# A change to a kernel

A Trainium2 kernel in raw Bass. Each change is traced through the code before it is run; then its result is given, and at the end why.

## The inputs

From the reference program:

~~~python
D_MODEL = 2048
BATCH = 1
SEQ = 256
DEPTH = 2
HEAD_DIM = 64
DIFF_HEADS = 8
DIFF_QK = 2 * DIFF_HEADS * HEAD_DIM
DIFF_V_DIM = 2 * HEAD_DIM
DIFF_V = DIFF_HEADS * DIFF_V_DIM
Q_BLOCK = 128
SWA_Q_HEADS = 16
SWA_KV_HEADS = 2
SWA_GROUP = SWA_Q_HEADS // SWA_KV_HEADS
SWA_WINDOW = 128
SWA_BLOCK = 128
SWA_Q = SWA_Q_HEADS * HEAD_DIM
SWA_KV = SWA_KV_HEADS * HEAD_DIM
EVEN_SPLITS = [DIFF_QK, DIFF_QK, DIFF_V, SWA_Q, SWA_KV, SWA_KV]
EVEN_IN = sum(EVEN_SPLITS)
MIX_WIDTH = DIFF_V + SWA_Q
LRU_WIDTH = D_MODEL
LRU_BLOCKS = 8
LRU_BLOCK_DIM = LRU_WIDTH // LRU_BLOCKS
CONV_WIDTH = 4
LRU_C = 8.0
D_FF = 4 * D_MODEL
N_EVEN = (DEPTH + 1) // 2
N_ODD = DEPTH // 2
EPS = 1e-6
DEPTH_2 = 1
ATTN_WIDTH = D_MODEL // 2
SSM_WIDTH = D_MODEL - ATTN_WIDTH
HEAD_DIM_2 = 128
N_HEADS = ATTN_WIDTH // HEAD_DIM_2
ROT_DIM = HEAD_DIM_2 // 4
ROPE_THETA = 500000.0
DILATED_PATTERNS = ((128, 1), (512, 4), (2048, 16))
ATT_BLOCK = 128
SSM_GROUP = 16
SSM_STATE = 64
DT_MIN = 1e-3
def setup_inputs(seed=0):
    out = dict(first_inputs(seed))
    for name, value in second_inputs(seed + 1).items():
        if name != "x":
            out[name + "_2"] = value
    return out
def setup_inputs(seed=0):
    import zlib
    import numpy as np
    out = dict(_drawn_inputs(seed))
    spreads = {}
    factors = {'even_sinks': 3.428,
     'odd_gate_b': 8.0,
     'norm1_g_2': 8.0,
     'a_re_2': 64.0,
     'a_im_2': 57.04,
     'log_dt_2': 64.0,
     'b_re_2': 64.0,
     'b_im_2': 64.0,
     'c_re_2': 64.0,
     'c_im_2': 64.0,
     'b_glu_2': 28.19,
     'norm2_g_2': 7.657,
     'final_g_2': 7.766}
    for name, (base, spread) in spreads.items():
        noise = np.random.default_rng([zlib.crc32(name.encode()), seed]).standard_normal(out[name].shape)
        drawn = base * np.exp(spread * noise) if base else spread * noise
        out[name] = __import__('jax').numpy.asarray(drawn.astype(out[name].dtype))
    for name, factor in factors.items():
        out[name] = (out[name] * factor).astype(out[name].dtype)
    return out
~~~

## The kernel

This version passes the check below. Parts that the changes do not touch are left out, as marked.

~~~python
from collections import namedtuple
from contextlib import ExitStack, contextmanager
import math
import numpy as np
import concourse.bass as bass
from concourse import mybir
F32 = mybir.dt.float32
F32R = mybir.dt.float32r
ALU = mybir.AluOpType
ACT = mybir.ActivationFunctionType
AX_X = mybir.AxisListType.X
P = 128
SEQ = 256
M = SEQ // P
D = 2048
KT = D // P
CH = 512
KU = 2
UNIT = KU * CH
NCH = D // CH
RAW_SLOTS, RING, AHEAD = 6, 5, 3
# ... lines 22 to 26 left out
HALF = SEQ // 2
# ... lines 28 to 32 left out
C_ARE, C_AIM, C_LDT = 256, 288, 320
# ... lines 34 to 37 left out
SEMAPHORES = {
# ... lines 39 to 54 left out
    "unit_used": "tensor: the products with a unit are done, its hi and lo slots are free",
    "half_used": "tensor: the products of a chunk's first token tile are done",
    "half_free_act": "scalar has read a chunk's first token tile out of PSUM",
    "half_free_dve": "vector has read a chunk's first token tile out of PSUM",
    "psum_free_act": "scalar has read a chunk out of its PSUM pair",
    "psum_free_dve": "vector has read a chunk out of its PSUM pair",
    "staged": "vector: a chunk is staged for its turn (squared, gelu or rotary applied)",
# ... lines 62 to 67 stand in the diff
    "rs_ready": "vector: its reciprocal, the stage's rms factors",
    "gain_loaded0": "an even chunk of a gain is on all partitions (16 a chunk)",
    "gain_loaded1": "the same for an odd chunk",
    "gain_used": "vector: it is multiplied in",
    "x_ready": "vector: a chunk of the residual stream (of a token tile, in a lead with a norm) is up to date",
# ... lines 73 to 166 left out
Pending = namedtuple("Pending", "kind ps to width")
class Tally:
    def __init__(self):
        self.n, self.turn, self.stride, self.evacuated_by = {}, None, {}, None
    def add(self, name, k=1):
        self.n[name] = self.n.get(name, 0) + k
        return self.at(name)
    def any(self, name, back=0):
        return self.n.get(name, 0) > back
    def at(self, name, back=0):
        value = self.n.get(name, 0) - back
        return value if self.turn is None or not self.stride.get(name) else self.turn * self.stride[name] + value
    @contextmanager
    def loop(self, turn, trips, **stride):
        before = dict(self.n)
        self.turn, self.stride = turn, stride
        yield
        self.turn, self.stride = None, {}
# ... lines 185 to 188 left out
def build(nc, i, out):
# ... lines 190 to 200 left out
    with ExitStack() as ctx:
        base = 18688
        K = 1024
        def at(name, offset, shape, dt=F32):
            return nc.alloc_sbuf_tensor_at(name, [P] + shape, dt, offset=base + int(offset * K))
        raw = at("raw", 0, [RAW_SLOTS, UNIT])
# ... lines 207 to 212 stand in the diff
        col = at("col", 168, [3 * P])
# ... lines 214 to 251 left out
        pair = [ctx.enter_context(nc.psum_tensor(f"pair{k}", [P, M, CH], F32)) for k in range(2)]
        turn_ps = ctx.enter_context(nc.psum_tensor("turn_ps", [P, 4, SEQ], F32))
        misc_ps = ctx.enter_context(nc.psum_tensor("misc_ps", [P, 2, CH], F32))
        scratch_b = nc.dram_tensor("scratch_b", (8, P, 4 * P), F32).ap()
        scratch_c = nc.dram_tensor("scratch_c", (8, P, 5 * P), F32).ap()
        scratch_r = nc.dram_tensor("scratch_r", (8, P, 8 * HALF), F32).ap()
        sems = {name: ctx.enter_context(nc.semaphore(name)) for name in SEMAPHORES}
        SS, SSX, TOT, ROOT, RPOST, RS, LAM = 0, 8, 16, 18, 20, 22, 24
# ... lines 260 to 265 stand in the diff
        BU, Y_LAST, GLU, OUT_SSM, OUT_ATT = 13, 61, 64, 72, 88
        ITEMS = [(pr, m) for pr in range(4) for m in range(M)]
# ... lines 268 to 292 left out
        def batch_step(slot, after):
            for b, (_, end, _) in enumerate(BATCHES):
                k = 16 + 2 * end - 1
                if FIRST + 2 * k + (k >= 24) + 5 + after == slot:
                    return b
            return None
# ... lines 299 to 308 stand in the diff
                self.eng, self.T = eng, Tally()
            @contextmanager
            def loop(self, trips, **stride):
                with self.eng.Fori(0, trips) as turn:
                    with self.T.loop(turn, trips, **stride):
                        yield turn
            def nothing(self, *_, **__):
# ... lines 316 to 322 stand in the diff
                return 4 if prev.kind == "rope" or prev.kind == "gelu" == kind else min(3, units - 2)
            def lead_psum(self, k):
                if k % 3 == 0:
                    return [turn_ps[:, 2 * h].rearrange("p (k s) -> p k s", s=P) for h in range(2)]
                ps = (pair[1], misc_ps)[k % 3 - 1]
                return [ps[:, h, 0:SEQ].rearrange("p (k s) -> p k s", s=P) for h in range(2)]
            def late_psum(self, p, plain=False):
                if plain and p == 2:
                    return [turn_ps[:, 2 * h:2 * h + 2] for h in range(2)]
                ps = (pair[1], misc_ps, None, pair[1])[p] if plain else (pair[1], misc_ps)[p - 2]
                return [ps[:, h].rearrange("p (k s) -> p k s", s=SEQ) for h in range(2)]
            HALF = {"psum_free_act": "half_free_act", "psum_free_dve": "half_free_dve"}
# ... lines 335 to 337 left out
        class Sync(Program):
            def setup(self):
# ... lines 340 to 356 left out
                ):
                    sp.dma_start(dst, src).then_inc(sems["loaded"], 16)
# ... lines 359 to 373 left out
            def unit(self, src, width=CH):
                u = self.T.n.get("unit", 0)
                if self.T.turn is not None or u >= RAW_SLOTS:
                    self.eng.wait_ge(sems["lo_ready"], self.T.at("unit", RAW_SLOTS - 1))
                dst = raw[:, u % RAW_SLOTS].rearrange("p (t n) -> p t n", n=width)
                self.eng.dma_start(dst, src).then_inc(sems[f"raw{u % RAW_SLOTS}"], 16)
                self.T.add("unit")
            def chunk(self, kind, w, units=8, width=CH, lead=None, slot=None, prep=None, **_):
                src, t0, col0 = w
                if lead and lead.kind == "post":
                    self.T.add("x_ready", len(TILES))
                cols = slice(col0, col0 + width) if isinstance(col0, int) else bass.ds(col0, width)
                for j in range(units):
                    if self.preloaded:
                        self.preloaded -= 1
                        continue
                    each = UNIT // width
                    k = each * j
                    tiles = slice(t0 + k, t0 + k + each) if isinstance(t0, int) else bass.ds(t0 + k, each)
                    self.unit(src[:, tiles, cols], width)
                    if prep is not None:
                        self.prepare(prep, j)
                    if slot is not None:
                        self.mix_at(slot + j)
# ... lines 398 to 470 left out
            def final(self):
                for m in range(M):
                    for who, n in (("out_ready_act", 0), ("out_ready_dve", 3), ("out_ready_act", 1), ("out_ready_dve", 2)):
                        self.eng.wait_ge(sems[who], self.T.add(who))
                        cols = slice(n * CH, (n + 1) * CH)
                        self.eng.dma_start(out_v[:, m, cols], acc[:, m, cols]).then_inc(sems["stored"], 16)
                self.eng.wait_ge(sems["stored"], 16 * 4 * M)
        class Scalar(Program):
# ... lines 479 to 492 left out
            def conv(self):
# ... lines 494 to 498 left out
                if T.turn is not None or u >= RING:
                    self.eng.wait_ge(sems["unit_used"], T.at("unit", RING - 1))
                nc.scalar.activation(hi[:, r], raw[:, slot], ACT.Copy).then_inc(sems["hi_ready"], 1)
                T.add("unit")
            def evac(self, kind, ps, m, dst=None, width=CH):
# ... lines 504 to 508 left out
                if by == "psum_free_act":
                    if m == 0:
                        self.eng.wait_ge(sems["turned"], T.at("turned"))
                        if kind == "gelu":
                            self.eng.wait_ge(sems["staged"], T.at("staged"))
                        self.eng.wait_ge(sems["half_used"], T.at("half_used"))
# ... lines 515 to 520 stand in the diff
                        for c in range(2):
                            a = nc.scalar.activation(stg[:, m, P + 64 * c:P + 64 * c + 64],
# ... lines 523 to 529 stand in the diff
                if kind == "gelu":
                    self.eng.wait_ge(sems[by], T.at(by))
                    nc.scalar.activation(tmp[:], stg[:], ACT.Square).then_inc(sems["gelu_a"], 1)
                    T.add("gelu_a")
                if kind in ("relu2", "rope"):
                    T.add("staged")
            def gelu_finish(self):
                T = self.T
                self.eng.wait_ge(sems["gelu_b"], T.add("gelu_b"))
                nc.scalar.activation(tmp[:], tmp[:], ACT.Tanh, scale=GELU_3 / 2).then_inc(sems["gelu_a"], 1)
                T.add("gelu_a")
                T.add("staged")
            def square_sums(self, n):
                self.eng.wait_ge(sems["psum_free_dve"], self.T.at("psum_free_dve"))
# ... lines 544 to 549 left out
            def split(self, to):
                T = self.T
                T.add("turned")
                if to[0] == "conv":
                    self.eng.wait_ge(sems["turned"], T.at("turned"))
                    self.eng.wait_ge(sems["split_done"], T.at("split_done"))
# ... lines 556 to 562 left out
                elif to[0] in ("plain", "halves"):
                    self.eng.wait_ge(sems["turned"], T.at("turned"))
# ... lines 565 to 569 left out
                    a.then_inc(sems["split_done"], 1)
                elif to[0] is not None:
                    self.eng.wait_ge(sems["turned"], T.at("turned"))
                    nc.scalar.activation(to[0], turn_ps[:], ACT.Copy).then_inc(sems["split_hi"], 1)
                    T.add("split_hi")
                T.add("split_done")
            def split_conv(self, to):
                T, done = self.T, "conv_done" if to[0] == "conv" else "lru_z"
                self.eng.wait_ge(sems[done], T.add(done))
                nc.scalar.activation(ht_h[:, to[1]:to[1] + 4], conv_o[:], ACT.Copy, scale=1.0 if to[0] == "conv" else 0.5
                                     ).then_inc(sems["split_hi"], 1)
                T.add("split_hi")
            def chunk(self, kind, w, units=8, width=CH, prev=None, lead=None, to=None, dst=None, n=0, ss=True,
                      more=False, final=False, gate=None, lru=None, constant=False, slot=None, slot1=None, prep=None, bank=0,
                      stage=None, tail=False, parts=(), xlead=None, **_):
                T, ps = self.T, pair[bank]
                T.add("pe", units)
                if lead and lead.kind != "plain":
# ... lines 588 to 591 left out
                    self.evac(kind, ps, 0, dst, width)
                    self.conv()
# ... lines 594 to 600 stand in the diff
                            self.evac(kind, ps, 0, dst, width)
                        self.conv()
# ... lines 603 to 624 left out
                        if j == 3 and final and n < NCH - 1:
                            for k in ((0, 1) if n == 0 else (n + 1,)):
# ... lines 627 to 632 stand in the diff
                            self.gelu_finish()
                        if j == 2 and constant:
                            self.lru_constant()
                        if j in (1, 2) and gate is not None:
                            self.gate(gate, j - 1)
                        if j == 4 and lru is not None:
# ... lines 639 to 644 stand in the diff
                if tail:
                    nc.scalar.activation(unused, eps_col, ACT.Sqrt)
                    return
                if final:
# ... lines 649 to 656 stand in the diff
                if q % 2:
                    self.eng.wait_ge(sems["staged"], self.T.at("staged"))
                nc.scalar.dma_start(gains[q % 2], src.partition_broadcast(P)).then_inc(sems[f"gain_loaded{q % 2}"], 16)
            def lead(self, lead):
# ... lines 661 to 663 left out
                if lead.kind in ("first", "plain"):
                    self.root(D)
                    self.eng.wait_ge(sems["rs_ready"], self.T.add("rs_ready"))
            def post_lead(self, lead):
# ... lines 668 to 691 left out
                self.eng.wait_ge(sems["rs_ready"], T.add("rs_ready"))
            def out_square(self, m):
                T, free = self.T, ("half_free_dve", "psum_free_dve")[m]
                self.eng.wait_ge(sems[free], T.at(free))
# ... lines 696 to 707 left out
                self.eng.wait_ge(sems["psum_free_dve"], self.T.at("psum_free_dve"))
# ... lines 709 to 717 left out
                    self.eng.wait_ge(sems["turned"], T.add("turned"))
# ... lines 719 to 722 left out
                    a.then_inc(sems["split_hi"], 1)
# ... lines 724 to 733 left out
                    self.eng.wait_ge(sems["turned"], T.add("turned"))
# ... lines 735 to 738 left out
                    a.then_inc(sems["split_hi"], 1)
# ... lines 740 to 749 left out
                self.eng.wait_ge(sems["turned"], T.add("turned"))
# ... lines 751 to 758 left out
                    a.then_inc(sems["split_hi"], 1)
# ... lines 760 to 762 left out
                    self.eng.wait_ge(sems["psum_free_dve"], T.at("psum_free_dve", 3 - n))
# ... lines 764 to 784 left out
            def gate(self, c, g):
                T, ps = self.T, (pair[1], misc_ps)[g]
                self.eng.wait_ge(sems["unit_used"], self.gates_done - 1 + g)
# ... lines 788 to 871 left out
                self.eng.wait_ge(sems["unit_used"], self.T.at("pe"))
# ... lines 873 to 976 left out
                self.eng.wait_ge(sems["unit_used"], self.glu_base + 4 * half + 4)
# ... lines 978 to 1017 left out
                    self.eng.wait_ge(sems["rs_ready"], T.add("rs_ready"))
# ... lines 1019 to 1021 left out
        class Vector(Program):
# ... lines 1023 to 1037 left out
            def conv(self):
# ... lines 1039 to 1042 left out
                self.eng.wait_ge(sems["hi_ready"], T.at("unit", -1))
                nc.vector.tensor_tensor(lo[:, r], raw[:, slot], hi[:, r].bitcast(F32),
                                        ALU.subtract).then_inc(sems["lo_ready"], 1)
                T.add("unit")
            def evac(self, kind, ps, m, dst=None, width=CH, pe=None):
# ... lines 1048 to 1052 left out
                if by == "psum_free_act":
                    if m == 0:
                        return
                    if kind == "relu2":
                        self.eng.wait_ge(sems[by], T.at(by))
                        nc.vector.tensor_tensor(stg[:], stg[:], stg[:], ALU.mult).then_inc(sems["staged"], 1)
# ... lines 1059 to 1067 left out
                if m == 0:
                    if kind == "up":
                        self.eng.wait_ge(sems["psum_free_act"], T.at("psum_free_act"))
                    self.eng.wait_ge(sems["half_used"], T.at("half_used"))
                else:
# ... lines 1073 to 1078 stand in the diff
                    a = nc.vector.tensor_tensor(dst[:, m], ps[:, m], dst[:, m], ALU.add)
                a.then_inc(sems[by if m else self.HALF[by]], 1)
            def gelu_finish(self):
                T = self.T
                self.eng.wait_ge(sems["gelu_a"], T.add("gelu_a"))
                nc.vector.scalar_tensor_tensor(stg[:], tmp[:], 1.0, stg[:], ALU.add, ALU.mult).then_inc(sems["staged"], 1)
                T.add("staged")
            def rope(self):
# ... lines 1087 to 1093 left out
                ins.then_inc(sems["dve_step"], 1)
                self.eng.wait_ge(sems["dve_step"], self.T.add("dve_step"))
                nc.vector.tensor_tensor(x1, q[:, 0], q[:, 1], ALU.subtract)
                ins = nc.vector.tensor_tensor(x2, q[:, 2], q[:, 3], ALU.add)
                ins.then_inc(sems["staged"], 1)
                self.T.add("staged")
            def split(self, to):
# ... lines 1101 to 1104 left out
                if to[0] == "lru":
                    self.eng.wait_ge(sems["turned"], T.at("turned"))
# ... lines 1107 to 1115 left out
                if to[0] is None:
                    self.eng.wait_ge(sems["turned"], T.at("turned"))
                    a = nc.vector.tensor_copy(to[1], turn_ps[:, 0:to[1].shape[1]])
                else:
# ... lines 1120 to 1125 stand in the diff
                if j:
                    self.eng.wait_ge(sems["dve_step"], T.n["tap_at"])
# ... lines 1128 to 1135 left out
                    a.then_inc(sems["dve_step"], 1)
# ... lines 1137 to 1141 left out
            def split_conv(self, to):
                T, kind, t0 = self.T, *to
                self.eng.wait_ge(sems["split_hi"], T.add("split_hi"))
# ... lines 1145 to 1149 left out
                a.then_inc(sems["split_done"], 1)
            def chunk(self, kind, w, units=8, width=CH, prev=None, lead=None, to=None, dst=None, n=0, ss=True,
                      more=False, final=False, gate=None, lru=None, constant=False, slot=None, slot1=None, bank=0,
                      stage=None, tail=False, parts=(), xlead=None, **_):
                T, ps = self.T, pair[bank]
                T.add("pe", units)
                if lead and lead.kind != "plain":
# ... lines 1157 to 1160 left out
                    self.evac(kind, ps, 0, dst, width)
                    self.conv()
# ... lines 1163 to 1169 stand in the diff
                            if at_j == j and what == "split":
                                self.late_lo(xlead, p, True)
                        if lead and j == units - 3:
                            self.eng.wait_ge(sems["squared"], T.add("squared", 4))
                            self.norm_factor(SSX, RS, "rs_ready")
# ... lines 1175 to 1180 left out
                        if j == (0 if units == 4 else 3) and stage is not None and n:
# ... lines 1182 to 1187 stand in the diff
                            self.split_conv(prev.to)
# ... lines 1189 to 1194 left out
                        if j == 5 and lru is not None:
# ... lines 1196 to 1201 stand in the diff
                    return
# ... lines 1203 to 1209 stand in the diff
                self.lo_part(lead, 0)
# ... lines 1211 to 1219 left out
            def post_lead(self, lead):
# ... lines 1221 to 1249 left out
                halves = st(SSX, 8).rearrange("p (m n) -> p m n", m=M)[:, :, 0:2]
                nc.vector.tensor_reduce(st(TOT, M), halves, AX_X, ALU.add).then_inc(sems["tot_ready"], 1)
                T.add("tot_ready")
# ... lines 1253 to 1259 stand in the diff
                self.eng.wait_ge(sems["squared"], T.add("squared"))
# ... lines 1261 to 1265 left out
                nc.vector.reciprocal(st(RPOST + m), st(ROOT + m)).then_inc(sems["dve_step"], 1)
                self.eng.wait_ge(sems["dve_step"], T.add("dve_step"))
            def apply_gain(self, n):
                T, cols = self.T, slice(n * CH, (n + 1) * CH)
# ... lines 1270 to 1282 left out
            def tile_lo(self, lead, p, m):
                T, src, tok = self.T, self.lead_psum(TILES.index((p, m))), slice(m * P, (m + 1) * P)
                T.add("turned", 2)
                for h in range(2):
                    self.eng.wait_ge(sems["split_hi"], T.add("split_hi"))
# ... lines 1288 to 1292 left out
                    a.then_inc(sems["split_done"], 1)
# ... lines 1294 to 1305 left out
                    ins.then_inc(sems["dve_step"], 1)
                    self.eng.wait_ge(sems["dve_step"], T.add("dve_step"))
            def residual(self, p, m):
                T, cols = self.T, slice(p * CH, (p + 1) * CH)
# ... lines 1310 to 1319 left out
                    self.eng.wait_ge(sems["split_hi"], T.add("split_hi"))
# ... lines 1321 to 1325 left out
                    a.then_inc(sems["split_done"], 1)
# ... lines 1327 to 1332 left out
                    self.eng.wait_ge(sems["split_hi"], T.add("split_hi"))
# ... lines 1334 to 1342 left out
                    a.then_inc(sems["split_done"], 1)
# ... lines 1344 to 1348 left out
                nc.vector.tensor_scalar(z[2], lam, -1.0, None, ALU.mult).then_inc(sems["dve_step"], 1)
                self.eng.wait_ge(sems["dve_step"], T.add("dve_step"))
# ... lines 1351 to 1353 left out
                nc.vector.tensor_scalar(z[3], z[1], 2.0, None, ALU.add).then_inc(sems["dve_step"], 1)
                self.eng.wait_ge(sems["dve_step"], T.add("dve_step"))
                nc.vector.reciprocal(z[4], z[3]).then_inc(sems["dve_step"], 1)
                self.eng.wait_ge(sems["dve_step"], T.add("dve_step"))
                nc.vector.tensor_tensor(z[3], z[1], z[4], ALU.mult).then_inc(sems["dve_step"], 1)
                self.eng.wait_ge(sems["dve_step"], T.add("dve_step"))
                nc.vector.tensor_tensor(z[4], z[3], z[3], ALU.mult).then_inc(sems["dve_step"], 1)
                self.eng.wait_ge(sems["dve_step"], T.add("dve_step"))
                nc.vector.tensor_scalar(z[5], z[4], 1.0 / 17, None, ALU.mult).then_inc(sems["dve_step"], 1)
                self.eng.wait_ge(sems["dve_step"], T.add("dve_step"))
                for odd in (15, 13, 11, 9, 7, 5, 3):
                    ins = nc.vector.scalar_tensor_tensor(z[5], z[5], 1.0 / odd, z[4], ALU.add, ALU.mult)
                    ins.then_inc(sems["dve_step"], 1)
                    self.eng.wait_ge(sems["dve_step"], T.add("dve_step"))
                nc.vector.scalar_tensor_tensor(z[5], z[5], 1.0, z[3], ALU.add, ALU.mult).then_inc(sems["dve_step"], 1)
                self.eng.wait_ge(sems["dve_step"], T.add("dve_step"))
                nc.vector.tensor_scalar(z[6], lam, 0.0, 8.0, ALU.min, ALU.mult).then_inc(sems["dve_step"], 1)
                self.eng.wait_ge(sems["dve_step"], T.add("dve_step"))
# ... lines 1372 to 1400 left out
                                                   ).then_inc(sems["dve_step"], 1)
                    self.eng.wait_ge(sems["dve_step"], self.T.add("dve_step"))
# ... lines 1403 to 1422 left out
                a.then_inc(sems["dve_step"], 1)
                self.eng.wait_ge(sems["dve_step"], T.add("dve_step"))
                nc.vector.tensor_reduce(st(LAMS, 2), probs[:, 0, :, 0:64], AX_X, ALU.add).then_inc(sems["lam_dot"], 1)
                nc.vector.tensor_scalar(subg[:], subg[:], 1.0 - LAMBDA_INIT, None, ALU.mult)
                nc.vector.tensor_scalar(nsink, sink[:], -1.0, None, ALU.mult).then_inc(sems["dve_step"], 1)
                self.eng.wait_ge(sems["dve_step"], T.add("dve_step"))
# ... lines 1429 to 1438 left out
                    mk.unsqueeze(1).to_broadcast([P, 2, keys]), ALU.mult, ALU.add).then_inc(sems["dve_step"], 1)
                self.eng.wait_ge(sems["dve_step"], T.add("dve_step"))
                a = nc.vector.tensor_reduce(st(MAXN + q, 2), scores[:, b, :, 0:keys], AX_X, ALU.max, negate=True)
                if kind == "window":
                    a.then_inc(sems["dve_step"], 1)
                    self.eng.wait_ge(sems["dve_step"], T.add("dve_step"))
# ... lines 1445 to 1452 left out
                                            ALU.add).then_inc(sems["dve_step"], 1)
                    self.eng.wait_ge(sems["dve_step"], T.add("dve_step"))
# ... lines 1455 to 1457 left out
                    nc.vector.reciprocal(st(r, 2), st(SUMS + q, 2)).then_inc(sems["dve_step"], 1)
                    self.eng.wait_ge(sems["dve_step"], T.add("dve_step"))
                    nc.vector.tensor_scalar(pb, sc[:, 0], st(r), None, ALU.mult)
                    nc.vector.tensor_tensor(st(r + 1), st(r + 1), st(LAM), ALU.mult).then_inc(sems["dve_step"], 1)
                    self.eng.wait_ge(sems["dve_step"], T.add("dve_step"))
# ... lines 1463 to 1686 left out
            def gained(self, n):
                T, cols = self.T, slice(n * CH, (n + 1) * CH)
# ... lines 1689 to 1713 left out
        class Tensor(Program):
# ... lines 1715 to 1722 left out
            def unit(self, x, ps, t0, first, last, width, tokens=(0, 1)):
                T, each, (xh, xl) = self.T, UNIT // width, x
                r = T.n.get("unit", 0) % RING
                if 0 in tokens:
                    self.eng.wait_ge(sems["lo_ready"], T.at("unit", -1))
# ... lines 1728 to 1736 left out
                if 1 in tokens:
                    mm.then_inc(sems["unit_used"], 1)
# ... lines 1739 to 1741 left out
            def pair_free(self):
                T, last = self.T, self.last_by
                for name in ("psum_free_act", "psum_free_dve"):
                    if name == last:
                        self.eng.wait_ge(sems[self.HALF[name]], T.at(self.HALF[name]))
                    elif T.any(name):
                        self.eng.wait_ge(sems[name], T.at(name))
            def other_half_free(self):
                if self.last_by:
                    self.eng.wait_ge(sems[self.last_by], self.T.at(self.last_by))
            last_by = None
            def turn(self, prev):
                self.eng.wait_ge(sems[self.STAGED[prev.kind]], self.T.at(self.STAGED[prev.kind]))
                self.eng.wait_ge(sems["split_done"], self.T.at("split_done"))
                tiles = prev.to[2] if len(prev.to) > 2 else 4
                for k in range(tiles):
                    for m in range(M):
                        a = nc.tensor.transpose(turn_ps[:, k, m * P:(m + 1) * P], stg[:, m, k * P:(k + 1) * P],
                                                ident[:])
                a.then_inc(sems["turned"], 1)
                self.T.add("turned")
                self.T.add("split_done")
# ... lines 1764 to 1769 stand in the diff
                    self.pair_free()
                if prep == 8:
# ... lines 1772 to 1777 left out
                end = 4 if tail else 2
# ... lines 1779 to 1781 left out
                for group in groups:
                    whole = len(group) == 1
                    for m in range(1 if whole else M):
                        if m and 0 in group:
                            self.other_half_free()
# ... lines 1787 to 1793 stand in the diff
                                if (m, j) in ((0, 3), (1, 0)):
# ... lines 1795 to 1802 left out
                            self.unit(x, ps, self.tile(x_tiles, width, j), j == 0, j == units - 1, width,
# ... lines 1804 to 1829 left out
                self.last_by = self.BY[kind]
                T.add(self.last_by)
# ... lines 1832 to 1837 stand in the diff
            def turn_x(self, p):
# ... lines 1839 to 1841 left out
                self.eng.wait_ge(sems["psum_free_dve"], T.at("psum_free_dve"))
# ... lines 1843 to 1845 left out
                for h in range(2):
# ... lines 1847 to 1850 left out
                    a.then_inc(sems["turned"], 1)
                T.add("turned", 2)
                T.add("split_done", 2)
            def turn_late(self, p):
# ... lines 1855 to 1858 left out
                for h in range(2):
# ... lines 1860 to 1863 left out
                    a.then_inc(sems["turned"], 1)
# ... lines 1865 to 1923 left out
            def gates(self, c):
# ... lines 1925 to 1928 left out
                for g in range(2):
                    ps, r = (pair[1], misc_ps)[g], T.n["unit"] % RING
# ... lines 1931 to 1956 left out
            def head_scores(self, k):
# ... lines 1958 to 1963 left out
                for s in range(2):
                    half = slice(64 * s, 64 * s + 64)
# ... lines 1966 to 2125 left out
            def glu(self, prev):
                T = self.T
                for half in range(2):
# ... lines 2129 to 2133 left out
                    for kk in range(4):
# ... lines 2135 to 2139 left out
                        for e in range(4):
                            cols = slice(e * P, (e + 1) * P)
                            for k in range(KU):
                                t = KU * Y_ORDER[kk] + k
                                first, last = kk == 0 and k == 0 and e % 2 == 0, kk == 3 and k == KU - 1
# ... lines 2145 to 2157 left out
        class Pool(Program):
# ... lines 2159 to 2173 left out
            def s5_params(self, step):
# ... lines 2175 to 2183 left out
                are, aim = col[:, C_ARE:C_ARE + 32], col[:, C_AIM:C_AIM + 32]
# ... lines 2185 to 2256 left out
            def glu(self, prev):
# ... lines 2258 to 2264 stand in the diff
                    self.prepare(prep)
                if slot is not None:
                    for j in range(units):
                        self.mix_at(slot + j)
            def prepare(self, g):
# ... lines 2270 to 2310 left out
                nc.gpsimd.tensor_tensor(cb, cb, t2, ALU.subtract).then_inc(sems["c_scaled"], 1)
# ... lines 2312 to 2319 left out
        XT, HT = (xt_h, xt_l), (ht_h, ht_l)
        def acc_cols(n):
            return acc[:, :, n * CH:(n + 1) * CH]
        def x_cols(n):
            return xres[:, :, n * CH:(n + 1) * CH]
        def ht_part(j):
            return ht_h[:, 4 * j:4 * j + 4], ht_l[:, 4 * j:4 * j + 4]
# ... lines 2327 to 2338 stand in the diff
                    e.s5_params(1)
# ... lines 2340 to 2349 left out
        def swiglu_group(e, g, hidden, lead=None, last=False):
            prev = None
            for j in range(hidden):
                c = g * D + j * CH
                first = lead is not None and j == 0
# ... lines 2355 to 2468 left out
~~~

## The check

Each version is built for the chip and then run in the instruction-level simulator with its race detector on. The run must end, and the outputs must be finite and agree with the reference within bounds. A version can fail by a data race, a semaphore race, a deadlock, NaN or inf, wrong values, a read of memory that it has not written, or a refusal by the build. The simulator fills memory that was never written with NaN and refuses most reads of bytes that still belong to an earlier tile. The race detector takes semaphore waits and drains, with what follows from them, as order. Queue order serves between TensorE's matmuls and transposes, except in the row-tile case below; on another engine it does not order a compute instruction's write after an earlier compute instruction's read, whatever the distance. It also counts as data races, when nothing orders them, two engines on one PSUM bank and 32-partition quadrant, reads included; two matmuls from different row tiles of one tiling mode into one bank and quadrant; and two Pool instructions in which different Q7 cores both read or both write the same 16 partitions, the cores being counted from each operand's start partition. A wait on an engine's compute instruction covers its earlier compute instructions. Most reads of SBUF or PSUM bytes last written under another tensor's name are refused, padding included.

## Change 1, to the kernel above

~~~diff
--- before.py
+++ after.py
@@ -62,6 +62,7 @@
     "turned": "tensor: a staged chunk, or a part of x, is turned in PSUM",
     "split_hi": "scalar: the hi part of turned features is written",
     "split_done": "vector: their lo part too (or scalar: they are copied), the turned PSUM is free",
+    "summed": "vector: the two halves of a chunk that comes out turned are added up, its four banks are free",
     "squared": "scalar: sums of squares of a chunk, or of a token tile of it, are written, tmp is free",
     "tot_ready": "vector: the tokens' sums of squares are added up",
     "root_ready": "scalar: root of the mean square + eps",
@@ -207,6 +208,7 @@
         hi = at("hi", 24, [RING, UNIT], F32R)
         lo = at("lo", 44, [RING, UNIT], F32R)
         xt_h, xt_l = at("xt_h", 64, [KT, SEQ], F32R), at("xt_l", 80, [KT, SEQ], F32R)
+        xt_hl = at("xt_hl", 64, [2, KT, SEQ], F32R)
         ht_h, ht_l = at("ht_h", 96, [KT, SEQ], F32R), at("ht_l", 112, [KT, SEQ], F32R)
         xres, acc = at("xres", 128, [M, D]), at("acc", 144, [M, D])
         stg, tmp = at("stg", 160, [M, CH]), at("tmp", 164, [M, CH])
@@ -260,6 +262,7 @@
         LAMS, MAXN, SUMS, RSUM, ESINK, SUB = 26, 32, 36, 40, 48, 64
         eps_col, nsink, unused = stat[:, 127:128], stat[:, 128:144], stat[:, 144:145]
         guard = stat[:, 145:146]
+        RS2 = 148
         def st(a, n=1):
             return stat[:, a:a + n]
         decay2 = stat[:, 160:160 + SSM_TILES]
@@ -299,10 +302,11 @@
         def roots(b):
             return stat[:, SUB:SUB + 16].rearrange("p (m h) -> p m h", m=M)[:, :, BATCHES[b][0]:BATCHES[b][1]]
         class Program:
+            BANKS = ((turn_ps[:].rearrange("p (a two) s -> p a (two s)", two=2), pair[0][:]), (pair[1][:], misc_ps[:]))
             TURNED = ("copy", "relu2", "gelu", "rope", "up", "kv")
             BY = {"kv": "psum_free_act", "copy": "psum_free_act", "relu2": "psum_free_act", "gelu": "psum_free_act",
                   "rope": "psum_free_act", "tokens": "psum_free_act", "silu": "psum_free_act",
-                  "up": "psum_free_dve", "add": "psum_free_dve", "set": "psum_free_dve", "into": "psum_free_dve"}
+                  "sum": "psum_free_dve", "first": "psum_free_dve", "up": "psum_free_dve", "add": "psum_free_dve", "set": "psum_free_dve", "into": "psum_free_dve"}
             STAGED = {"kv": "psum_free_act", "copy": "psum_free_act", "up": "psum_free_dve",
                       "relu2": "staged", "gelu": "staged", "rope": "staged"}
             def __init__(self, eng):
@@ -316,7 +320,7 @@
                 pass
             setup = chunk = gates = s5_params = glu = final = mix_at = heads_at = prepare = split_window = nothing
             def turn_slot(self, prev, units, kind):
-                if prev is None:
+                if prev is None or prev.kind == "flip":
                     return -1
                 if prev.to[0] == "conv":
                     return 2
@@ -515,6 +519,7 @@
                     else:
                         self.eng.wait_ge(sems["unit_used"], T.at("pe"))
                     func = {"relu2": ACT.Relu, "silu": ACT.Silu}.get(kind, ACT.Copy)
+                    scale = 1.0 if kind == "relu2" else st(RS + m)
                     if kind == "kv":
                         for c, to in ((0, stg[:, m, 0:P]), (P, v_swa[:, m])):
                             nc.scalar.activation(to, ps[:, m, c:c + P], ACT.Copy, scale=st(RS + m))
@@ -523,7 +528,7 @@
                                                      ps[:, m, 64 - 64 * c:128 - 64 * c], ACT.Copy, scale=st(RS + m))
                     else:
                         to = stg[:, m, 0:width] if dst is None else dst[:, m]
-                        a = nc.scalar.activation(to, ps[:, m, 0:width], func, scale=st(RS + m))
+                        a = nc.scalar.activation(to, ps[:, m, 0:width], func, scale=scale)
                     a.then_inc(sems[by if m else self.HALF[by]], 1)
                 if m == 0:
                     return
@@ -594,7 +599,7 @@
                 else:
                     at = self.turn_slot(prev, units, kind)
                     for j in range(units - AHEAD + 1 if tail else units):
-                        if j == units - 1:
+                        if j == units - 1 and kind != "flip":
                             if lead:
                                 self.root(D)
                                 self.eng.wait_ge(sems["rs_ready"], T.add("rs_ready"))
@@ -627,6 +632,8 @@
                                 self.load_gain(16 + k, i["final_g_2"][k * CH:(k + 1) * CH])
                         if j == at:
                             self.split(prev.to)
+                        if j == 2 and prev and prev.kind == "flip":
+                            self.flip_hi(prev)
                         if prev and (prev.to[0], j) in (("conv", at + 3), ("lru", at + 2)):
                             self.split_conv(prev.to)
                         if j == 0 and prev and prev.kind == "gelu":
@@ -639,6 +646,8 @@
                             self.lru_decay(lru)
                         if j == 6 and lru is not None:
                             self.lru_root(lru)
+                if kind == "flip":
+                    return Pending(kind, None, to, n)
                 if tail:
                     self.evac(kind, ps, 0, dst, width)
                 self.evac(kind, ps, 1, dst, width)
@@ -649,8 +658,15 @@
                     return
                 if kind in self.TURNED:
                     return Pending(kind, ps, to, width)
-                if kind in ("add", "set") and ss:
+                if kind in ("add", "set", "sum", "first") and ss:
                     self.unsquared = n
+            def flip_hi(self, prev):
+                T = self.T
+                self.eng.wait_ge(sems["staged"], T.add("staged"))
+                nc.scalar.activation(prev.to[0], stg[:].rearrange("p m (f s) -> p (m f) s", s=SEQ), ACT.Copy
+                                     ).then_inc(sems["split_hi"], 1)
+                T.add("split_hi")
+                T.add("split_done")
             def load_gain(self, q, src):
                 if q >= 2:
                     self.eng.wait_ge(sems["gain_used"], q - 1)
@@ -1073,6 +1089,10 @@
                     self.eng.wait_ge(sems["unit_used"], pe or T.at("pe"))
                 if kind == "up":
                     a = nc.vector.scalar_tensor_tensor(stg[:, m], ps[:, m], st(RS + m), stg[:, m], ALU.mult, ALU.mult)
+                elif kind == "first":
+                    a = nc.vector.tensor_scalar(dst[:, m], ps[:, m], st(RS2 + m), None, ALU.mult)
+                elif kind == "sum":
+                    a = nc.vector.scalar_tensor_tensor(dst[:, m], ps[:, m], st(RS2 + m), dst[:, m], ALU.mult, ALU.add)
                 elif kind == "set":
                     a = nc.vector.tensor_copy(dst[:, m], ps[:, m])
                 else:
@@ -1120,6 +1140,24 @@
                     self.eng.wait_ge(sems["split_hi"], T.add("split_hi"))
                     a = nc.vector.tensor_tensor(to[1], turn_ps[:], to[0].bitcast(F32), ALU.subtract)
                 a.then_inc(sems["split_done"], 1)
+                T.add("split_done")
+            def flip_sum(self, prev):
+                T, sums = self.T, stg[:].rearrange("p m (f s) -> p m f s", s=SEQ)
+                self.eng.wait_ge(sems["unit_used"], self.flip_pe)
+                for half, banks in enumerate(self.BANKS[prev.width % 2]):
+                    a = nc.vector.tensor_tensor(sums[:, half], banks[:, :, 0:SEQ], banks[:, :, SEQ:2 * SEQ], ALU.add)
+                a.then_inc(sems["summed"], 1)
+                T.add("summed")
+            def flip_square(self, prev):
+                T = self.T
+                self.eng.wait_ge(sems["summed"], T.at("summed"))
+                nc.vector.scalar_tensor_tensor(stg[:], stg[:], 0.0, stg[:], ALU.max, ALU.mult).then_inc(sems["staged"], 1)
+                T.add("staged")
+            def flip_lo(self, prev):
+                T = self.T
+                self.eng.wait_ge(sems["split_hi"], T.add("split_hi"))
+                nc.vector.tensor_tensor(prev.to[1], stg[:].rearrange("p m (f s) -> p (m f) s", s=SEQ),
+                                        prev.to[0].bitcast(F32), ALU.subtract).then_inc(sems["split_done"], 1)
                 T.add("split_done")
             def conv_tap(self, t0, j):
                 T = self.T
@@ -1163,7 +1201,7 @@
                 else:
                     at = self.turn_slot(prev, units, kind)
                     for j in range(units - AHEAD + 1 if tail else units):
-                        if j == units - 1:
+                        if j == units - 1 and kind != "flip":
                             self.evac(kind, ps, 0, dst, width)
                         self.conv()
                         for p, what, at_j in parts:
@@ -1182,6 +1220,8 @@
                             self.apply_gain(n - 1)
                         if j == at:
                             self.split(prev.to)
+                        if prev and prev.kind == "flip" and j in (0, 1, 3):
+                            (self.flip_sum, self.flip_square, None, self.flip_lo)[j](prev)
                         if prev and prev.to[0] == "conv" and j in (at + 1, at + 2):
                             self.conv_tap(prev.to[1], j - at)
                         if prev and (prev.to[0], j) in (("conv", at + 3), ("lru", at + 2)):
@@ -1196,6 +1236,9 @@
                             self.lru_ratio(lru)
                         if j == 7 and lru is not None:
                             self.lru_drive(lru)
+                if kind == "flip":
+                    self.flip_pe = T.at("pe")
+                    return Pending(kind, None, to, n)
                 if tail:
                     self.evac(kind, ps, 0, dst, width)
                     self.unread = kind, ps, 1, dst, width, T.at("pe")
@@ -1203,7 +1246,7 @@
                 self.evac(kind, ps, 1, dst, width)
                 if kind in self.TURNED:
                     return Pending(kind, ps, to, width)
-                if kind in ("add", "set") and ss:
+                if kind in ("add", "set", "sum", "first") and ss:
                     T.add("squared")
             def lead(self, lead):
                 kind = lead.kind
@@ -1253,7 +1296,9 @@
                 self.conv()
                 self.eng.wait_ge(sems["root_ready"], T.add("root_ready"))
                 nc.vector.reciprocal(st(RS, M), st(ROOT, M)).then_inc(sems["rs_ready"], 1)
-                T.add("rs_ready")
+                self.eng.wait_ge(sems["rs_ready"], T.add("rs_ready"))
+                nc.vector.tensor_tensor(st(RS2, M), st(RS, M), st(RS, M), ALU.mult).then_inc(sems["dve_step"], 1)
+                self.eng.wait_ge(sems["dve_step"], T.add("dve_step"))
                 self.conv()
             def sum_squares(self, m):
                 T = self.T
@@ -1764,6 +1809,11 @@
             def chunk(self, kind, w, x=None, units=8, width=CH, prev=None, lead=None, to=None, n=0, x_tiles=None,
                       slot=None, slot1=None, prep=None, bank=0, ready=None, tail=False, final=False, parts=(), **_):
                 T, ps = self.T, pair[bank]
+                if kind == "flip":
+                    return self.flip_chunk(x, prev, to, n, units)
+                if prev and prev.kind == "flip":
+                    T.add("split_done")
+                    self.eng.wait_ge(sems["summed"], T.at("summed", 1))
                 if bank:
                     self.eng.wait_ge(sems["psum_free_act"], T.at("psum_free_act", 1))
                 else:
@@ -1787,7 +1837,7 @@
                         for j in group:
                             if j == at and m == 0:
                                 self.turn(prev)
-                            if j == units - end and m == 0 and prev and kind in ("add", "set", "into"):
+                            if j == units - end and m == 0 and prev and kind in ("add", "set", "into", "sum", "first"):
                                 self.eng.wait_ge(sems["split_done"], T.at("split_done"))
                             if post:
                                 self.tile_wait(lead, j, 1 if whole else m)
@@ -1832,6 +1882,40 @@
                 if kind in ("relu2", "gelu", "rope"):
                     T.add("staged")
                 return Pending(kind, ps, to, width) if kind in self.TURNED else None
+            def flip_chunk(self, x, prev, to, n, units):
+                T = self.T
+                if prev and prev.kind == "flip":
+                    T.add("split_done")
+                    self.eng.wait_ge(sems["summed"], T.at("summed", 1))
+                else:
+                    self.settled = T.at("split_done")
+                    self.eng.wait_ge(sems["summed"], T.at("summed"))
+                self.eng.wait_ge(sems["split_done"], self.settled)
+                at = self.turn_slot(prev, units, "flip")
+                for j in range(units):
+                    if j == at:
+                        self.turn(prev)
+                        self.settled = T.at("split_done")
+                    r = T.n["unit"] % RING
+                    self.eng.wait_ge(sems["lo_ready"], T.at("unit", -1))
+                    h, l = (w[:, r].rearrange("p (t n) -> p t n", t=KU) for w in (hi, lo))
+                    for k in range(KU):
+                        t, s, e = KU * j + k, j == 0 and k == 0, j == units - 1 and k == KU - 1
+                        for f in range(4):
+                            if s and f >= 2 and n % 2 == 0:
+                                self.own_half_free(f - 2)
+                            ps, cols = self.BANKS[n % 2][f // 2][:, f % 2], slice(f * P, (f + 1) * P)
+                            nc.tensor.matmul(ps, h[:, k, cols], xt_hl[:, :, t], start=s, stop=False)
+                            a = nc.tensor.matmul(ps[:, 0:SEQ], l[:, k, cols], x[0][:, t], start=False, stop=e)
+                    a.then_inc(sems["unit_used"], 1)
+                    T.add("unit")
+                T.add("summed")
+                T.add("staged")
+                return Pending("flip", None, to, n)
+            def own_half_free(self, m):
+                last = self.last_by
+                name = last if m else self.HALF[last]
+                self.eng.wait_ge(sems[name], self.T.at(name))
             def tile_wait(self, lead, j, m):
                 before = 2 * TILES.index((j // 2, m)) if j < 4 else LATE[j // 2]
                 self.eng.wait_ge(sems["split_done"], self.T.n["lead_base"] + before + j % 2 + 1)
@@ -2258,7 +2342,8 @@
                 self.T.add("psum_free_act", 2)
             def chunk(self, kind, w, lead=None, slot=None, prep=None, units=8, **_):
                 T = self.T
-                T.add(self.BY[kind])
+                if kind != "flip":
+                    T.add(self.BY[kind])
                 if lead and lead.kind == "post":
                     self.eng.wait_ge(sems["x_ready"], T.add("x_ready", len(TILES)))
                 if prep is not None and prep < 8:
@@ -2327,12 +2412,15 @@
         def mlp_group(e, w1, w2, g, lead=None, params=False, prep=False, stage=None):
             prev = None
             for j in range(4):
-                prev = e.chunk("relu2", (w1, 0, g * D + j * CH), x=XT, to=ht_part(j), prev=prev,
-                               lead=lead if j == 0 else None, prep=j if prep else None)
+                w, first = (w1, 0, g * D + j * CH), lead if j == 0 else None
+                if first or prep:
+                    prev = e.chunk("relu2", w, x=XT, to=ht_part(j), prev=prev, lead=first, prep=j if prep else None)
+                else:
+                    prev = e.chunk("flip", w, x=XT, to=ht_part(j), prev=prev, n=j)
                 if params and j == 0:
                     e.s5_params(0)
             for n in range(NCH):
-                e.chunk("set" if lead else "add", (w2, g * KT, n * CH), x=HT, dst=acc_cols(n), n=n,
+                e.chunk("first" if lead else "sum", (w2, g * KT, n * CH), x=HT, dst=acc_cols(n), n=n,
                         prev=prev if n == 0 else None, ss=stage is not None, more=n < NCH - 1, stage=stage,
                         tail=stage is not None and n == NCH - 1, prep=4 + n if prep else None)
                 if params and n == 1:
~~~

### Trace

1. The hunks in order.
- `SEMAPHORES`: new `summed`.
- SBUF: new `xt_hl` at 64 K, `[2, KT, SEQ]` F32R, over the bytes of `xt_h` and `xt_l`.
- `RS2 = 148`, two columns of `stat`.
- `Program`: `BANKS` over `turn_ps`, `pair[0]`, `pair[1]`, `misc_ps`; `BY` gains `sum` and `first`; `turn_slot` gives -1 after a flip.
- Scalar: relu2 evacuates with scale 1.0; the j == units-1 evacuation is skipped for flips; `flip_hi` at j == 2; an early return; `sum` and `first` set `unsquared`.
- Vector: `first` and `sum` evacuations with `RS2`; `flip_sum`, `flip_square`, `flip_lo` at j = 0, 1, 3; `flip_pe`; `post_lead` computes `RS2`.
- Tensor: `flip_chunk`, `own_half_free`, and waits on `summed` after a flip.
- Pool: no `BY` count for flips.
- `mlp_group`: flips where there is neither a lead nor prep; `first`/`sum` for the second product.

2. Arithmetic of the new factor. `relu2` no longer scales by `RS`, and `flip_square` computes max(s,0)·s, also unscaled. The second product is multiplied by `RS2` = `RS`·`RS`. For a positive `RS`, relu(rs·s)² = rs²·relu(s)², so the algebra holds for lead chunks and flips alike. `RS2` columns 148 and 149 lie between `guard` (145) and `decay2` (160). Whether an omitted line uses them is not visible. In `post_lead` the product waits on `rs_ready` first and on `dve_step` after, so both reads after writes on VectorE are covered.

3. Shapes in `flip_chunk`. `h[:, k, cols]` is [128,128] stationary and `xt_hl[:, :, t]` is [128,2,256], 512 moving columns into one 2 KiB bank. The second product puts `l`·x_hi on columns 0:256. The bank therefore holds (h+l)·x_hi on the left and h·x_lo on the right. Only the first product of each bank has `start`, at k = 0 and j = 0, and the second adds onto the same columns. The last `stop` falls on columns 0:256, and a stop flag has no effect on the data. Four banks per chunk, f = 0..3, map to `stg` halves as f//2. This agrees with `sums[:, half]`.

4. Do the banks alternate safely? In a lead group, j = 0 is relu2, n = 1 uses `pair[1]` and `misc_ps`, n = 2 uses `turn_ps` and `pair[0]`, and n = 3 returns to the first set.
- n = 1: `turn(prev)` runs at `min(3, 6)` = 3 and writes `turn_ps`, which this chunk does not accumulate in; `settled` then includes the split.
- n = 2: it waits for `settled`, so `turn_ps` has been read out. `own_half_free(0)` and `(1)` cover `pair[0]`. `summed` is waited at 1-1 = 0.
- n = 3: it waits for `summed` at 2-1 = 1, the release of n = 1's banks.
- The following `first` chunk waits for 3-1 = 2, the release of `pair[0]`.

No bank conflict is found here.

5. Can `flip_sum` of chunk n+1 overwrite `stg` while `flip_lo` of chunk n still reads it? VectorE program order alone does not settle a write after a read. `flip_lo` runs at j = 3. The conversion at j = 4 precedes the chunk's end, and with AHEAD = 3 it is unit 7 of that chunk. TensorE waits for its `lo_ready` before unit 7, and `flip_sum` waits for `unit_used` at `flip_pe`. The chain from the `lo` instruction through TensorE back to VectorE covers the earlier `flip_lo`. `flip_hi` on ScalarE is covered because `flip_lo` waits for `split_hi`. No race on `stg`.

6. Counters. Per flip VectorE raises `summed` and `staged` once and `split_done` once; ScalarE raises `split_hi` once. TensorE's tally adds `summed` and `staged` at the chunk's end and `split_done` at the next chunk. ScalarE adds `staged`, `split_hi` and `split_done` in `flip_hi`. These agree, and no cyclic wait appears: TensorE's n+1 waits only on sums two chunks back, and VectorE's sum waits only on finished units.

7. Operands of `flip_sum`: `tensor_tensor(sums[:, half], banks[:, :, 0:SEQ], banks[:, :, SEQ:2 * SEQ], ALU.add)`. Both tensor inputs are in PSUM. The Trainium skill's PSUM page states that a VectorE instruction may take at most one tensor input from PSUM, and that with two the second reads as zeros without an error. On the chip the h·x_lo term would vanish. Whether the builder refuses this or the simulator models it does not follow from the printed lines. It is a real fault all the same.

8. Who writes `xt_hl`? Sizes: `xt_h` is 16·256·4 = 16384 bytes at 64 K, `xt_l` the same at 80 K, so `xt_hl`, 32768 bytes, covers both exactly. The name occurs in the change twice: its `at(...)` line and `nc.tensor.matmul(ps, h[:, k, cols], xt_hl[:, :, t], ...)`. `XT = (xt_h, xt_l)` is unchanged. No diff line redirects the lead's writes, and no omitted line can write `xt_hl`, since the name did not exist before.

9. Could the read be accepted because the addresses match? The data order is right: index 0 is the hi part and index 1 the lo part, and the lead's waits cover the timing. The stated check, however, refuses most reads of bytes last written under another tensor's name. The x features are written as `xt_h` and `xt_l`, and the first flip product reads them as `xt_hl`. The other operand of the low product, `x[0][:, t]`, keeps the original name and is fine. The refusal occurs at j = 0, k = 0, f = 0 of the first flip, before `flip_sum` is ever executed.

10. Remaining places. `Program.BANKS` is evaluated in the class body after the PSUM tensors exist. The Pool tally skips only flips, which release nothing by `BY`. `kind in (... "sum", "first")` keeps the `split_done` wait before the last units of `w2`. These close.

11. Ranking. The aliased read of `xt_hl` happens on every schedule, at the first flip product. The doubled PSUM input comes later in execution, though a strict builder might reject it earlier; that behaviour is not shown. The expected failure is a refused read of bytes that belong to `xt_h` and `xt_l`, with a build refusal over the two PSUM inputs as the main alternative.

Verdict before the run: it reads memory that it has not written, or goes out of bounds (chance of passing: 19 in 100).

### Result

The version was refused by the build.

~~~text
AssertionError: tensor_tensor: in0 and in1 cannot both be in PSUM; an instruction reads at most one non-scalar input from PSUM (copy one to SBUF first)
  line 2429, in mlp_stage: mlp_group(e, w_mlp1[layer], w_mlp2[layer], 0, lead, params=layer == 1)
  line 2419, in mlp_group: prev = e.chunk("flip", w, x=XT, to=ht_part(j), prev=prev, n=j)
  line 1224, in chunk: (self.flip_sum, self.flip_square, None, self.flip_lo)[j](prev)
  line 1148, in flip_sum: a = nc.vector.tensor_tensor(sums[:, half], banks[:, :, 0:SEQ], banks[:, :, SEQ:2 * SEQ], ALU.add)
~~~

## Trying a fix

Step 7 found it: in `flip_sum`, line 1148, in0 is `banks[:, :, 0:SEQ]` and in1 is `banks[:, :, SEQ:2 * SEQ]`, both PSUM views, which line 1224 reaches at j == 0. Steps 8 and 9 also hold: `xt_hl` is never written under its own name, so that is mended too.

~~~diff
--- before.py
+++ after.py
@@ -208,6 +208,6 @@
         hi = at("hi", 24, [RING, UNIT], F32R)
         lo = at("lo", 44, [RING, UNIT], F32R)
-        xt_h, xt_l = at("xt_h", 64, [KT, SEQ], F32R), at("xt_l", 80, [KT, SEQ], F32R)
         xt_hl = at("xt_hl", 64, [2, KT, SEQ], F32R)
+        xt_h, xt_l = xt_hl[:, 0], xt_hl[:, 1]
         ht_h, ht_l = at("ht_h", 96, [KT, SEQ], F32R), at("ht_l", 112, [KT, SEQ], F32R)
         xres, acc = at("xres", 128, [M, D]), at("acc", 144, [M, D])
@@ -1146,5 +1146,6 @@
                 self.eng.wait_ge(sems["unit_used"], self.flip_pe)
                 for half, banks in enumerate(self.BANKS[prev.width % 2]):
-                    a = nc.vector.tensor_tensor(sums[:, half], banks[:, :, 0:SEQ], banks[:, :, SEQ:2 * SEQ], ALU.add)
+                    a = nc.vector.tensor_reduce(sums[:, half], banks.rearrange("p a (two s) -> p a s two", two=2),
+                                                AX_X, ALU.add)
                 a.then_inc(sems["summed"], 1)
                 T.add("summed")
~~~

One reduction over the pair of columns s and SEQ + s has a single PSUM input and gives the same sum, with no new semaphore count. Making `xt_h` and `xt_l` views of `xt_hl` keeps the 32768 bytes and lets every read use the name that was written. The risks are left-out lines that need `xt_h` as a tensor rather than a view, and the tensor program, whose flat 512-column output against a two-part moving operand may yet be refused. Chance of passing: 57 in 100.

The patched version passed the check.

The run confirms that both hunks together build and pass; the patched version was not run on a chip. It cures the fault: one reduction with a single PSUM input replaces the two-input add, adds no order and gives up no part of the change. The views of `xt_hl` were not tested alone, so the run does not prove that the aliased read would have been refused. Neither risk named in the forecast came about.

## Why change 1 failed

The deciding rule is that a VectorE instruction takes at most one tensor input from PSUM. It comes from the message and from the Trainium skill's PSUM page. Before the change the printed evacuations kept to it: "up" and "add" pair one PSUM input, `ps[:, m]`, with `stg[:, m]` or `dst[:, m]` in SBUF. The assertion fires while the vector program is written out, so semaphores and timing play no part.

On a chip. The build refuses this version, so no program exists and nothing reaches a chip.

The trace in hindsight. Step 7 quoted the guilty line and the right rule, but left open whether the builder refuses it, and step 11 ranked it second because it "comes later in execution". That was the wrong order: the operands break a hardware rule, and the builder meets every instruction before any runs.

Steps 8 and 9 hold that `xt_hl` has no writer under its own name. Under the stated check such a read is refused, but no run reached it. The patched version does not have this fault.

To carry over. When a change adds a two-tensor VectorE instruction, look up the memory of each input: two in PSUM break the one-input limit. Rank such an operand fault, which the build can refuse, ahead of anything met only in a run.
